# A change to a kernel

A Trainium2 kernel in raw Bass. Each change is traced through the code before it is run; then its result is given, and at the end why.

## The inputs

From the reference program:

~~~python
D_MODEL = 1024
BATCH = 1
SEQ = 512
DEPTH = 2
N_MIXERS = 3
N_A = len(range(0, DEPTH, N_MIXERS))
N_B = len(range(1, DEPTH, N_MIXERS))
N_C = len(range(2, DEPTH, N_MIXERS))
N_SUBLAYERS = 3
N_MOD = 3
CONV_WIDTH = 31
N_HEADS = 16
HEAD_DIM = D_MODEL // N_HEADS
Q_BLOCK = 128
POOL_WINDOWS = (2, 4, 8, 16)
POOL_GROUPS = len(POOL_WINDOWS)
POOL_GROUP_DIM = D_MODEL // POOL_GROUPS
D_FF = ((8 * D_MODEL // 3 + 127) // 128) * 128
EPS = 1e-6
kernel_name = "hybrid_conv_stickbreak_pool_macaron"
_drawn_inputs = setup_inputs
def setup_inputs(seed: int = 0) -> dict:
    key = jax.random.key(seed)
    ks = jax.random.split(key, 26)
    n = lambda k, shape, s: jax.random.normal(k, shape, jnp.float32) * s
    D, F, G = D_MODEL, D_FF, POOL_GROUP_DIM
    return {
        "x": n(ks[0], (BATCH, SEQ, D), 1.0),
        "c": n(ks[1], (BATCH, D), 1.0),
        "cond_w": n(ks[2], (D, D), D ** -0.5),
        "cond_b": n(ks[3], (D,), 0.02),
        "ada_w": n(ks[4], (DEPTH, D, N_SUBLAYERS * N_MOD * D), 0.1 * D ** -0.5),
        "ada_b": n(ks[5], (DEPTH, N_SUBLAYERS * N_MOD * D), 0.02),
        "norm_g": 1.0 + n(ks[6], (DEPTH, N_SUBLAYERS, D), 0.02),
        "ffn_w1": n(ks[7], (DEPTH, 2, D, F), D ** -0.5),
        "ffn_w3": n(ks[8], (DEPTH, 2, D, F), D ** -0.5),
        "ffn_w2": n(ks[9], (DEPTH, 2, F, D), F ** -0.5),
        "a_w_in": n(ks[10], (N_A, D, 2 * D), D ** -0.5),
        "a_b_in": n(ks[11], (N_A, 2 * D), 0.02),
        "a_dw": n(ks[12], (N_A, CONV_WIDTH, D), CONV_WIDTH ** -0.5),
        "a_dw_b": n(ks[13], (N_A, D), 0.02),
        "a_ln_g": 1.0 + n(ks[14], (N_A, D), 0.02),
        "a_ln_b": n(ks[15], (N_A, D), 0.02),
        "a_w_out": n(ks[16], (N_A, D, D), D ** -0.5),
        "a_b_out": n(ks[17], (N_A, D), 0.02),
        "b_w_qkv": n(ks[18], (N_B, D, 3 * D), D ** -0.5),
        "b_q_g": 1.0 + n(ks[19], (N_B, HEAD_DIM), 0.02),
        "b_k_g": 1.0 + n(ks[20], (N_B, HEAD_DIM), 0.02),
        "b_w_o": n(ks[21], (N_B, D, D), D ** -0.5),
        "p_w": n(ks[22], (N_C, POOL_GROUPS, G, G), G ** -0.5),
        "p_b": n(ks[23], (N_C, POOL_GROUPS, G), 0.02),
        "p_scale": 1.0 + n(ks[24], (N_C, D), 0.1),
    }
def setup_inputs(seed=0):
    import zlib
    import numpy as np
    out = dict(_drawn_inputs(seed))
    spreads = {}
    factors = {'cond_b': 8.0,
     'a_b_in': 4.394,
     'a_ln_g': 4.194,
     'a_ln_b': 4.71,
     'a_b_out': 2.816,
     'b_q_g': 8.0,
     'b_k_g': 22.63}
    for name, (base, spread) in spreads.items():
        noise = np.random.default_rng([zlib.crc32(name.encode()), seed]).standard_normal(out[name].shape)
        drawn = base * np.exp(spread * noise) if base else spread * noise
        out[name] = __import__('jax').numpy.asarray(drawn.astype(out[name].dtype))
    for name, factor in factors.items():
        out[name] = (out[name] * factor).astype(out[name].dtype)
    return out
~~~

## The kernel

This version passes the check below. Parts that the changes do not touch are left out, as marked.

~~~python
from contextlib import ExitStack
import numpy as np
import concourse.bass as bass
# ... lines 4 to 9 stand in the diff
S = 512
D = 1024
F = 2816
KD = D // P
KF = F // P
HF = KF // 2
W = 31
TP = [8] * 6 + [11, 16]
TG = [9] * 6 + [6, 3]
TV = [31 - p - g for p, g in zip(TP, TG)]
NPROD = 8
HEADS = 16
HD = D // HEADS
# ... lines 23 to 28 stand in the diff
NFFN = 4
PIECE = [slice(512, 1280), slice(0, 512)]
QL = S + (S - P) + P + (S - 2 * P)
N_UP = [0, 50, 88, 142]
# ... lines 33 to 40 left out
for _name, _n in (("norm_g", 6 * KD), ("ada_b", 2 * 9 * KD), ("cond_b", KD), ("c", KD), ("b_in", 2 * KD),
                  ("dw_b", KD), ("ln_g", KD), ("ln_b", KD), ("b_out", KD), ("qk_g", 2)):
# ... lines 43 to 51 left out
def trunk(nc, x_in, up_in, down_in, mix_in, ada_in, vec_in, dw_in, con_in, ind_in, sel_in, out):
    ctx = ExitStack()
    with ctx:
        def sb(name, shape, dt=F32):
            return ctx.enter_context(nc.sbuf_tensor(name, shape, dt))
        def sem(name):
            return ctx.enter_context(nc.semaphore(name))
        x = sb("x", [P, KD, S])
        h_hi = sb("h_hi", [P, KD, S], F32R)
        h_lo = sb("h_lo", [P, KD, S], F32R)
        act_tmp = sb("act_tmp", [P, 2, S])
        with nc.sbuf_tensor("sq_tmp", [P, 2, S], F32) as sq_tmp:
            pass
        parts = sb("parts", [P, 2, S], F32R)
        ss = sb("ss", [P, S])
# ... lines 67 to 75 left out
        e_pre = sb("e_pre", [P, KD])
        e_col = sb("e_col", [P, KD])
        gs = sb("gs", [P, KD])
        gb = sb("gb", [P, KD])
# ... lines 80 to 85 stand in the diff
        wsp = [w0, None]
        with ExitStack() as scope:
            def ov(name, shape, dt=F32):
                return scope.enter_context(nc.sbuf_tensor(name, shape, dt))
# ... lines 90 to 92 left out
            g_hi = ov("g_hi", [P, KF, S], F32R)
            g_lo = ov("g_lo", [P, KF, S], F32R)
# ... lines 95 to 97 left out
        with ExitStack() as scope:
            ov("pad_b", [P, 4 * SLAB])
            v = ov("v", [P, KD, S])
            u = ov("u", [P, 2, S + W - 1])
            u_hi = ov("u_hi", [P, 2, S + W - 1], F32R)
            u_lo = ov("u_lo", [P, 2, S + W - 1], F32R)
            v_odd = ov("v_odd", [P, S])
            v_pool = ov("v_pool", [P, 2, S])
            v_sum = ov("v_sum", [P, S])
            prod = ov("prod", [P, NPROD, S])
# ... lines 108 to 110 left out
            dw_lo = ov("dw_lo", [P, KD, W])
        with ExitStack() as scope:
            qk_s = ov("qk_s", [P, 2, 4, S], F32R)
            sp_hi = ov("sp_hi", [P, QL], F32R)
# ... lines 115 to 126 stand in the diff
            sel = ov("sel", [32, KD, P], F32R)
            y = ov("y", [32, 4, S])
            y_hi = ov("y_hi", [32, S], F32R)
            y_lo = ov("y_lo", [32, S], F32R)
# ... lines 131 to 133 left out
        ps = ctx.enter_context(nc.psum_tensor("ps", [P, 8, S], F32))
        pair = [[ps[:, 0, :], ps[:, 1, :]], [ps[:, 2, :], ps[:, 3, :]]]
        down_ps = [ps[:, 4, :], ps[:, 5, :]]
        row = ps[:, 6, :]
        ada_ps = ps[:, 7, 0:8]
        mean_row = ps[:, 7, :]
        zps = ps[:, :, :].rearrange("p b s -> p (b s)")
# ... lines 141 to 150 left out
        lo_done = sem("lo_done")
        slab_done = sem("slab_done")
# ... lines 153 to 205 left out
        ind_done = sem("ind_done")
        yv_done = sem("yv_done")
        ysq_done = sem("ysq_done")
        yn_step = sem("yn_step")
# ... lines 210 to 228 stand in the diff
        block = ctx.enter_context(nc.Block())
        def vcol(name, i, n=1):
            return vec[:, VEC[name] + i:VEC[name] + i + n]
        def mod(layer, sub, which, i=0, n=KD):
            at = ((layer * 3 + sub) * 3 + which) * KD + i
            return mods[:, at:at + n]
        def f32(ap):
            return ap.bitcast(F32)
        def z_of(t, p):
            base = 3 * S * (t % 2)
            return zps[:, base + PIECE[p].start:base + PIECE[p].stop]
        def spread_bank(b):
            return down_ps[b % 2] if b < KD or b >= 14 else ps[:, 6 + b % 2, :]
# ... lines 242 to 252 left out
        def _(sp):
            def load(n, src, cols=SLAB):
                if n >= 2:
                    sp.wait_ge(lo_done, n - 1)
                sp.dma_start(raw[n % 2][:, 0:cols], src).then_inc(raw_s[n % 2], 16)
# ... lines 258 to 323 left out
            sp.wait_ge(cum_done, 2 * HEADS)
# ... lines 325 to 334 left out
        def _(pool):
# ... lines 336 to 350 left out
            def acc_lows(j, n):
                with pool.Fori(0, n) as i:
                    pool.wait_ge(acch_done, i + (N_SPLIT[j] + 1))
                    pool.tensor_tensor(acc_lo, ada_acc[:, :], f32(acc_hi), ALU.subtract).then_inc(accl_done, 1)
# ... lines 355 to 368 left out
            def tap_matrices(c):
                if c >= 2:
                    pool.wait_ge(tapp_done, c - 1)
                for part, weight in ((0, f32(dw_hi[:, c, W - TP[c]:])), (1, dw_lo[:, c, W - TP[c]:])):
                    pool.tensor_tensor(
# ... lines 374 to 376 left out
                        ALU.mult).then_inc(tapw_done, 1)
# ... lines 378 to 398 left out
                pool.tensor_tensor(ss[:, :], a, prod[:, c, :], ALU.add).then_inc(ss_step, 1)
            for m in range(3, 6):
                for c in range(KD):
                    squares(m, c)
# ... lines 403 to 424 stand in the diff
        @block.scalar
        def _(act):
            def hi(n, cols=SLAB):
                act.wait_ge(raw_s[n % 2], 16 * (n // 2 + 1))
                if n >= 2:
                    act.wait_ge(slab_done, n - 1)
                act.activation(wsp[n % 2][:, 0, 0:cols], raw[n % 2][:, 0:cols], ACT.Copy).then_inc(hi_done, 1)
# ... lines 432 to 439 left out
            def table():
                act.wait_ge(ones_done, 2)
                act.activation(st[:, 20:21], ones[:, 0:1], ACT.Sqrt)
            def root(m):
                act.wait_ge(stat_done, m + 1)
                act.activation(st[:, 4:8], row[:, 0:4], ACT.Sqrt, bias=eps_col, scale=1.0 / D) \
                    .then_inc(sqrt_done, 1)
            def h_his(m, layer, sub):
                for c in range(KD):
                    act.wait_ge(t_done, KD * m + c + 1)
                    shift = mod(layer, sub, 0, c, 1)
                    if c % 2:
                        act.activation(t_buf(c), t_buf(c), ACT.Identity, bias=shift).then_inc(hsum_done, 1)
                        act.wait_ge(hsum_done, h_odd_parts(m) + c // 2 + 1)
                        act.activation(h_hi[:, c, :], t_buf(c), ACT.Copy).then_inc(hhi_done, 1)
                    else:
                        act.activation(h_hi[:, c, :], t_buf(c), ACT.Identity, bias=shift).then_inc(hhi_done, 1)
            def up_step(j, i, s, split=True, ada=False):
                n = N_UP[j] + 2 * i + s
                if ada and s == 0:
                    act.wait_ge(ada_step, 8 * (Q_FFN[j] + i) + (STEP0 - 48))
                    act.activation(acc_hi, ada_acc[:, :], ACT.Copy).then_inc(acch_done, 1)
                act.wait_ge(slab_done, n + 1)
                act.activation(act_tmp[:, s, :], pair[s][0], ACT.Silu).then_inc(silu_done, 1)
                act.wait_ge(g_full, KF * j + 2 * i + s + 1)
                act.activation(g_hi[:, 2 * i + s, :], act_tmp[:, s, :], ACT.Copy).then_inc(ghi_done, 1)
                if split:
                    act.wait_ge(raw_s[s], 16 * (N_UP[j] // 2 + 2) + 16 * i)
                    act.activation(wsp[s][:, 0, :], raw[s][:, :], ACT.Copy).then_inc(hi_done, 1)
# ... lines 469 to 509 left out
            for c in range(KD):
                act.wait_ge(slab_done, N_CONV + c + 1)
# ... lines 512 to 514 left out
                act.activation(u_hi[:, c % 2, W - 1:], u[:, c % 2, W - 1:], ACT.Copy).then_inc(uhi_done, 1)
# ... lines 516 to 532 left out
            for c in range(KD):
                act.wait_ge(t_done, KD * 2 + c + 1)
                act.activation(t_buf(c), t_buf(c), ACT.Silu, scale=vcol("ln_g", c),
                               bias=vcol("ln_b", c)).then_inc(yact_done, 1)
                act.wait_ge(yact_done, c + 1)
                act.activation(h_hi[:, c, :], t_buf(c), ACT.Copy).then_inc(hhi_done, 1)
# ... lines 539 to 560 left out
            for s in range(12):
                if s < 11:
                    hi(N_QKV + s + 2)
                if s < 8:
                    for c in (2 * s, 2 * s + 1):
                        act.wait_ge(qk_done, c + 1)
                        if c >= 2:
                            act.wait_ge(ind_done, c - 1)
                        act.activation(sq_tmp[:, c % 2, :], qk[:, c, :], ACT.Square).then_inc(qksq_done, 1)
# ... lines 570 to 593 stand in the diff
                if t == 0:
# ... lines 595 to 616 stand in the diff
            h_his(6, 1, 2)
            ffn(3, None, None, last=True)
        @block.vector
        def _(dve):
            def lo(n, cols=SLAB):
                dve.wait_ge(hi_done, n + 1)
                dve.tensor_tensor(wsp[n % 2][:, 1, 0:cols], raw[n % 2][:, 0:cols], f32(wsp[n % 2][:, 0, 0:cols]), ALU.subtract) \
                    .then_inc(lo_done, 1)
            def ada_half(q, s, buf, acc, rows=4):
                for k in range(rows):
                    a = (sum(START_ROWS[:q]) if isinstance(q, int) and q < 6 else 8 * q + (STEP0 - 48)) + 4 * s + k
                    col = 4 * s + k
                    w = e_col[:, col:col + 1] if not isinstance(q, int) or q >= 2 else vcol("c", col)
                    if s == 0 and k == 0:
                        dve.tensor_scalar(acc, buf[:, k, :], w, None, ALU.mult).then_inc(ada_step, 1)
                    else:
                        dve.wait_ge(ada_step, a)
                        dve.scalar_tensor_tensor(out=acc, in0=buf[:, k, :], scalar=w, in1=acc, op0=ALU.mult,
# ... lines 635 to 643 left out
            def factor(m):
                vv, sd, y0, y1 = st[:, 0:4], st[:, 4:8], st[:, 8:12], st[:, 16:20]
                dve.wait_ge(sqrt_done, m + 1)
                dve.tensor_scalar(vv, row[:, 0:4], 1.0 / D, EPS, ALU.mult, ALU.add).then_inc(vec_step, 1)
                dve.reciprocal(y0, sd).then_inc(vec_step, 1)
                dve.wait_ge(vec_step, 4 * m + 2)
                dve.tensor_tensor(y1, y0, y0, ALU.mult).then_inc(vec_step, 1)
# ... lines 651 to 658 left out
                for part in range(2):
                    if part == 1:
                        dve.tensor_tensor(y0, sd, f32(st_r[:, :]), ALU.subtract).then_inc(facr_step, 1)
                    dve.wait_ge(facr_step, 2 * m + part + 1)
                    dve.tensor_tensor(
# ... lines 664 to 666 left out
                        ALU.mult).then_inc(rdiag_done, 1)
            def h_lows(m, layer, sub):
                dve.wait_ge(mod_done, 2 + 18 * layer + 6 * sub + 4)
                dve.scalar_tensor_tensor(out=gs[:, :], in0=mod(layer, sub, 1), scalar=1.0,
                                         in1=vcol("norm_g", (3 * layer + sub) * KD, KD), op0=ALU.add,
                                         op1=ALU.mult).then_inc(gs_done, 1)
# ... lines 673 to 676 left out
                for c in range(0, KD, 2):
                    for b in (c, c + 1):
# ... lines 679 to 682 left out
                        dve.scalar_tensor_tensor(out=t_buf(b), in0=x[:, b, :], scalar=gs[:, b:b + 1],
                                                 in1=row, op0=ALU.mult, op1=ALU.mult).then_inc(t_done, 1)
# ... lines 685 to 688 left out
            def gate(layer, sub, k, factor_):
                dve.wait_ge(mod_done, 2 + 18 * layer + 6 * sub + 6)
                dve.tensor_scalar(gt[:, :], mod(layer, sub, 2), 1.0, factor_, ALU.add, ALU.mult).then_inc(gate_done, 1)
                dve.wait_ge(gate_done, k)
            def x_add(d, src):
                dve.scalar_tensor_tensor(out=x[:, d, :], in0=src, scalar=gt[:, d:d + 1], in1=x[:, d, :],
                                         op0=ALU.mult, op1=ALU.add).then_inc(x_done, 1)
            def up_step(j, i, s, ada, split=True, take=True):
# ... lines 697 to 699 left out
                dve.tensor_tensor(act_tmp[:, s, :], act_tmp[:, s, :], pair[s][1], ALU.mult).then_inc(g_full, 1)
                dve.wait_ge(ghi_done, f + 1)
                dve.tensor_tensor(g_lo[:, 2 * i + s, :], act_tmp[:, s, :], f32(g_hi[:, 2 * i + s, :]),
                                  ALU.subtract).then_inc(g_done, 1)
# ... lines 704 to 774 left out
            dve.tensor_tensor(dw_lo[:, :, :], dw[:, :, :], f32(dw_hi[:, :, :]), ALU.subtract).then_inc(dws_done, 1)
            for b in range(2):
                dve.memset(u[:, b, 0:W - 1], 0.0)
                dve.memset(f32(u_hi[:, b, 0:W - 1]), 0.0)
                last = dve.memset(f32(u_lo[:, b, 0:W - 1]), 0.0)
                last.then_inc(pad_done, 1)
# ... lines 781 to 805 left out
            for c in range(KD):
                dve.wait_ge(sig_done, c + 1)
                dve.scalar_tensor_tensor(out=u[:, c % 2, W - 1:], in0=pair[c % 2][0], scalar=vcol("b_in", c),
                                         in1=act_tmp[:, c % 2, :], op0=ALU.add, op1=ALU.mult).then_inc(u_done, 1)
                dve.wait_ge(uhi_done, c + 1)
                dve.tensor_tensor(u_lo[:, c % 2, W - 1:], u[:, c % 2, W - 1:], f32(u_hi[:, c % 2, W - 1:]),
                                  ALU.subtract).then_inc(ulo_done, 1)
# ... lines 813 to 839 left out
            for c in range(KD + 1):
                if c < KD:
                    if c >= 4:
                        dve.wait_ge(h_done, h_parts(2) + c - 3)
                    dve.tensor_tensor(t_buf(c), v[:, c, :], row, ALU.mult).then_inc(t_done, 1)
# ... lines 845 to 850 left out
            dve.tensor_tensor(gb[:, :], gt[:, :], vcol("b_out", 0, KD), ALU.mult).then_inc(gb_done, 1)
# ... lines 852 to 855 left out
            for i in range(4):
# ... lines 857 to 860 left out
                for b in range(2):
                    if b == 0 and i >= 1:
                        dve.wait_ge(half_done, i)
                    else:
                        dve.wait_ge(slab_done, N_OUT + i + 1)
                    x_add(2 * i + b, pair[i % 2][b])
# ... lines 867 to 869 left out
            h_lows(4, 1, 0)
            lo(N_UP[2] + 1)
            ffn(2, 4, 1, 0, N_QKV)
# ... lines 873 to 878 stand in the diff
                dve.wait_ge(ind_done, KD * (g + 1))
                dve.tensor_scalar(y[:, 0, :], ps[0:32, 6 + g, :], 1.0 / HD, EPS, ALU.mult, ALU.add).then_inc(yv_done, 1)
                dve.wait_ge(ysq_done, g + 1)
                dve.reciprocal(y[:, 2, :], y[:, 1, :]).then_inc(yn_step, 1)
                dve.wait_ge(yn_step, 4 * g + 1)
                dve.tensor_tensor(y[:, 3, :], y[:, 2, :], y[:, 2, :], ALU.mult).then_inc(yn_step, 1)
                dve.wait_ge(yn_step, 4 * g + 2)
                dve.scalar_tensor_tensor(out=y[:, 3, :], in0=y[:, 3, :], scalar=-0.5, in1=y[:, 0, :], op0=ALU.mult,
                                         op1=ALU.mult).then_inc(yn_step, 1)
                dve.wait_ge(yn_step, 4 * g + 3)
                dve.scalar_tensor_tensor(out=y[:, 3, :], in0=y[:, 3, :], scalar=1.5, in1=y[:, 2, :], op0=ALU.add,
                                         op1=ALU.mult).then_inc(yn_step, 1)
                dve.wait_ge(yn_step, 4 * g + 4)
                if g == 1:
                    dve.wait_ge(bc_done, KD)
                dve.tensor_copy(y_hi[:, :], y[:, 3, :]).then_inc(y_done, 1)
                dve.wait_ge(y_done, 2 * g + 1)
# ... lines 896 to 915 stand in the diff
                    head_factors(0)
                if s == 8:
                    head_factors(1)
# ... lines 919 to 921 left out
            def split_qk(c):
                b = c % 2
                if c >= 2:
# ... lines 925 to 978 stand in the diff
                    lo(N_WO + i + 2)
                elif i == 2:
                    lo(N_UP[3])
                for b in range(2):
                    if b == 0 and i >= 1:
                        dve.wait_ge(half_done, 3 + i)
                    else:
                        dve.wait_ge(slab_done, N_WO + i + 1)
                    x_add(2 * i + b, pair[i % 2][b])
            h_lows(6, 1, 2)
            lo(N_UP[3] + 1)
            ffn(3, 6, 1, 2, None, last=True)
        @block.tensor
        def _(pe):
            def triple(dst, a_hi_, a_lo_, b_hi_, b_lo_, start, stop):
                pe.matmul(dst, a_hi_, b_hi_, start=start, stop=False, skip_group_check=True)
                pe.matmul(dst, a_hi_, b_lo_, start=False, stop=False, skip_group_check=True)
                return pe.matmul(dst, a_lo_, b_hi_, start=False, stop=stop, skip_group_check=True)
            def two_chunks(slot, banks, m=None, between=None):
                w = wsp[slot]
                for k in range(KD):
                    if k == 2 and between:
                        between()
                    at = [slice((2 * k + b) * P, (2 * k + b + 1) * P) for b in range(2)]
                    if m is None:
                        for b in range(2):
                            last = triple(banks[b], w[:, 0, at[b]], w[:, 1, at[b]], h_hi[:, k, :], h_lo[:, k, :],
# ... lines 1006 to 1016 left out
                    for b in range(2):
                        last = pe.matmul(banks[b], w[:, 0, at[b]], h_lo[:, k, :], start=False, stop=(k == KD - 1),
                                         skip_group_check=True)
                return last
            def two_chunks_in_turn(slot, banks):
                w = wsp[slot]
                for b in range(2):
                    for k in range(KD):
                        at = slice((2 * k + b) * P, (2 * k + b + 1) * P)
                        last = triple(banks[b], w[:, 0, at], w[:, 1, at], h_hi[:, k, :], h_lo[:, k, :],
                                      k == 0, k == KD - 1)
                    last.then_inc((half_done, slab_done)[b], 1)
# ... lines 1029 to 1031 left out
            def sums(m):
                def add(src, first, sem_):
                    for c in range(4):
                        last = pe.matmul(row[:, c:c + 1], src[:, c * P:(c + 1) * P], ones[:, 0:1],
                                         start=(first and c == 0), stop=(not first or m == 2), skip_group_check=True)
                    if sem_ is not None:
                        last.then_inc(sem_, 1)
# ... lines 1039 to 1051 left out
            def ada_reduce(q, acc):
                pe.wait_ge(ada_step, 8 * q + (STEP0 - 40))
                for c in range(4):
                    last = pe.matmul(ada_ps[:, 2 * c:2 * c + 1], acc[:, c * P:(c + 1) * P], ones[:, 0:1], start=True, stop=True)
                last.then_inc(ada_sum, 1)
            def ada_reduce_split(n):
                pe.wait_ge(accl_done, n)
                for c in range(4):
                    at = slice(c * P, (c + 1) * P)
                    pe.matmul(ada_ps[:, 2 * c:2 * c + 2], acc_hi[:, at], ones_r[:, 0:2], start=True, stop=False)
                    last = pe.matmul(ada_ps[:, 2 * c:2 * c + 2], acc_lo[:, at], ones_r[:, 0:2], start=False, stop=True)
                last.then_inc(ada_sum, 1)
            def start_group(q, between=None):
# ... lines 1065 to 1070 left out
                for c in range(4):
                    for k in range(START_ROWS[q] - 4, 4):
                        b = e_col[:, 4 + k:5 + k] if q >= 2 else vcol("c", 4 + k)
                        last = pe.matmul(ada_ps[:, 2 * c:2 * c + 1], w[:, k, c * P:(c + 1) * P], b,
                                         start=(c == 0 and k == START_ROWS[q] - 4), stop=False, skip_group_check=True)
                last.then_inc(start_pe, 1)
# ... lines 1077 to 1079 left out
                for c in range(4):
                    last = pe.matmul(ada_ps[:, 2 * c:2 * c + 1], act_tmp[:, q % 2, c * P:(c + 1) * P], ones[:, 0:1],
                                     start=False, stop=True, skip_group_check=True)
                last.then_inc(ada_sum, 1)
            def up_step(j, i, s, m, ada):
                pe.wait_ge(lo_done, N_UP[j] + 2 * i + s + 1)
                reduce_ = (lambda: ada_reduce_split(N_SPLIT[j] + i)) if ada and s == 1 else None
                two_chunks(s, pair[s], m, reduce_).then_inc(slab_done, 1)
            def ffn(j, m):
# ... lines 1089 to 1099 left out
                with pe.Fori(0, KD // 2) as i:
                    for s in range(2):
                        for half in range(2):
                            pe.wait_ge(lo_done, N_DOWN[j] + 4 * i + 2 * s + half + 1)
                            pe.wait_ge(g_done, KF * j + HF * (half + 1))
                            w = wsp[half]
                            for k in range(HF):
                                at = slice(k * P, (k + 1) * P)
                                f = HF * half + k
                                last = triple(down_ps[s], w[:, 0, at], w[:, 1, at], g_hi[:, f, :], g_lo[:, f, :],
                                              f == 0, f == KF - 1)
                            last.then_inc(slab_done, 1)
# ... lines 1112 to 1124 left out
            def conv_in(c):
# ... lines 1126 to 1128 left out
                two_chunks(c % 2, pair[c % 2], 1 if c == 0 else None).then_inc(slab_done, 1)
            def conv_taps(c):
# ... lines 1131 to 1135 left out
                for t in range(TP[c]):
                    at = slice(t * P, (t + 1) * P)
                    u0 = W - TP[c] + t
                    last = triple(down_ps[c % 2], w[:, 0, at], w[:, 1, at], u_hi[:, c % 2, u0:u0 + S],
                                  u_lo[:, c % 2, u0:u0 + S], t == 0, t == TP[c] - 1)
                last.then_inc(tapp_done, 1)
# ... lines 1142 to 1151 left out
            for i in range(4):
# ... lines 1153 to 1155 left out
                if i == 0:
                    two_chunks(0, pair[0], 2).then_inc(slab_done, 1)
                else:
                    two_chunks_in_turn(i % 2, pair[i % 2])
# ... lines 1160 to 1164 left out
            def head_sums(c):
                pe.wait_ge(con_s, 48)
                pe.wait_ge(qksq_done, c + 1)
                pe.matmul(ps[0:32, 6 + c // KD, :], ind[:, c % KD, :], sq_tmp[:, c % 2, :], start=(c % KD == 0),
# ... lines 1169 to 1175 left out
                pe.matmul(spread_bank(b), w, y_lo[:, :], start=False, stop=True).then_inc(bc_done, 1)
            for s in range(12):
                n = N_QKV + s
                pe.wait_ge(lo_done, n + 1)
                if s < 8:
                    two_chunks(s % 2, pair[s % 2], 5 if s == 0 else None).then_inc(slab_done, 1)
                else:
                    w = wsp[s % 2]
                    for c in range(4):
                        dst = pair[s % 2][c // 2][:, 256 * (c % 2):256 * (c % 2) + 256]
                        for k in range(KD):
                            at = slice(2 * P * k, 2 * P * (k + 1))
                            cols = slice(P * c, P * (c + 1))
                            last = triple(dst, h_hi[:, k, cols], h_lo[:, k, cols], w[:, 0, at], w[:, 1, at],
                                          k == 0, k == KD - 1)
                    last.then_inc(slab_done, 1)
                if 1 <= s <= 8:
                    head_sums(2 * s - 2)
                    head_sums(2 * s - 1)
                if s >= 5:
                    for b in range(2 * (s - 5), 2 * (s - 5) + 2):
                        head_spread(b)
# ... lines 1198 to 1267 stand in the diff
                                  k == 0, k == KD - 1)
            last.then_inc(slab_done, 1)
            for i in range(1, 4):
                pe.wait_ge(lo_done, N_WO + i + 1)
                if i >= 2:
                    pe.wait_ge(x_done, 4 * KD + 2 * (i - 1))
                two_chunks_in_turn(i % 2, pair[i % 2])
            stats(6)
            ffn(3, 6)
def kernel(**inputs):
# ... lines 1278 to 1280 left out
    def cols(v):
        return np.ascontiguousarray(v.reshape(-1, P).T)
    def slabs(w, rows, width):
        w = w.reshape(-1, w.shape[-2] // (rows * P), rows, P, w.shape[-1] // width, width)
        return w.transpose(0, 4, 1, 3, 2, 5).reshape(-1, P, rows * width)
    up = np.stack([a["ffn_w1"].reshape(NFFN, KD, P, KF, P), a["ffn_w3"].reshape(NFFN, KD, P, KF, P)], axis=4)
    up = up.transpose(0, 3, 2, 1, 4, 5).reshape(NFFN * KF, P, SLAB)
    down = slabs(a["ffn_w2"].reshape(NFFN, F, D), HF, P)
# ... lines 1289 to 1300 left out
    con = np.stack([np.eye(P), np.where(i[:, None] >= i[None, :], NEG, 0.0),
# ... lines 1302 to 1320 left out
~~~

## The check

Each version is built for the chip and then run in the instruction-level simulator with its race detector on. The run must end, and the outputs must be finite and agree with the reference within bounds. A version can fail by a data race, a semaphore race, a deadlock, NaN or inf, wrong values, a read of memory that it has not written, or a refusal by the build. The simulator fills memory that was never written with NaN and refuses most reads of bytes that still belong to an earlier tile.

## Change 1, to the kernel above

~~~diff
--- before.py
+++ after.py
@@ -4,6 +4,7 @@
 from concourse import mybir
 F32 = mybir.dt.float32
 F32R = mybir.dt.float32r
+U32 = mybir.dt.uint32
 ALU = mybir.AluOpType
 ACT = mybir.ActivationFunctionType
 P = 128
@@ -23,6 +24,7 @@
 EPS = 1e-6
 EXP_LN_SET = 6
 NEG = -1.0e30
+SIGNLESS = 0x7FFFFFFF
 SLAB = KD * 2 * P
 DOWN = HF * P
 GW = 512
@@ -80,6 +82,7 @@
         gt = sb("gt", [P, KD])
         st = sb("st", [P, 24])
         eps_col = st[:, 22:23]
+        q_gain = st[:, 23:24]
         raw0 = sb("raw0", [P, SLAB])
         w0 = sb("w0", [P, 2, SLAB], F32R)
         raw = [raw0, None]
@@ -115,12 +118,9 @@
             ov("pad_c", [P, 3 * SLAB - 2 * 4 * S - QL])
             sp_abs = ov("sp_abs", [P, 2, QL])
             sp_lo = ov("sp_lo", [P, QL], F32R)
-            a_hi = ov("a_hi", [P, QL], F32R)
-            a_lo = ov("a_lo", [P, QL], F32R)
-            a_f = ov("a_f", [P, QL])
+            a_f = ov("a_f", [P, 4, QL])
             qk = ov("qk", [P, 2 * KD, S])
-            v_hi = ov("v_hi", [P, 4, D], F32R)
-            v_lo = ov("v_lo", [P, 4, D], F32R)
+            v_f = ov("v_f", [P, 4, D])
             con = ov("con", [P, 4, P], F32R)
         with ExitStack() as scope:
             ov("pad_d", [P, 3 * SLAB])
@@ -210,19 +210,18 @@
         y_done = sem("y_done")
         bc_done = sem("bc_done")
         qkn_done = sem("qkn_done")
-        vhi_done = sem("vhi_done")
-        vlo_done = sem("vlo_done")
-        qks_step = sem("qks_step")
+        vf_done = sem("vf_done")
+        qg_done = sem("qg_done")
+        qkhi_done = sem("qkhi_done")
+        qklo_done = sem("qklo_done")
         z_done = sem("z_done")
         ln_step = sem("ln_step")
         sp_done = sem("sp_done")
         sphi_done = sem("sphi_done")
-        splo_b_done = sem("splo_b_done")
-        splo_a_done = sem("splo_a_done")
+        abs_done = sem("abs_done")
+        splo_done = sem("splo_done")
         cum_done = sem("cum_done")
         a_done = sem("a_done")
-        ahi_done = sem("ahi_done")
-        alo_done = sem("alo_done")
         av_done = sem("av_done")
         ohi_done = sem("ohi_done")
         o_done = sem("o_done")
@@ -403,22 +402,16 @@
                 h_odds(m)
                 if m < 5:
                     acc_lows(m - 2, min(Q_BODIES[m - 2], 10))
-            def sp_low(t):
-                pool.wait_ge(sphi_done, 2 * t + 1)
-                if t >= 1:
-                    pool.wait_ge(cum_done, 2 * t)
-                pool.tensor_tensor(sp_lo[:, PIECE[0]], sp_abs[:, t % 2, PIECE[0]], f32(sp_hi[:, PIECE[0]]),
-                                   ALU.subtract).then_inc(splo_b_done, 1)
-            def a_low(t):
-                pool.wait_ge(ahi_done, t + 1)
-                if t >= 1:
-                    pool.wait_ge(av_done, t)
-                pool.tensor_tensor(a_lo[:, :], a_f[:, :], f32(a_hi[:, :]), ALU.subtract).then_inc(alo_done, 1)
-            for t in range(HEADS):
-                sp_low(t)
-                if t >= 1:
-                    a_low(t - 1)
-            a_low(HEADS - 1)
+            def split_low(c):
+                b = c % 2
+                pool.wait_ge(qkhi_done, 2 * c + 1)
+                pool.tensor_tensor(qk_s[:, b, 1, :], qk[:, c, :], f32(qk_s[:, b, 0, :]), ALU.subtract) \
+                    .then_inc(qklo_done, 1)
+                pool.wait_ge(qkhi_done, 2 * c + 2)
+                pool.tensor_tensor(qk_s[:, b, 3, :], qk[:, KD + c, :], f32(qk_s[:, b, 2, :]), ALU.subtract) \
+                    .then_inc(qklo_done, 1)
+            for c in range(KD):
+                split_low(c)
             for c in range(KD):
                 squares(6, c)
             h_odds(6)
@@ -570,24 +563,21 @@
                 else:
                     act.wait_ge(slab_done, N_QKV + s + 1)
                     for b in range(2):
-                        act.activation(v_hi[:, 2 * b:2 * b + 2, 256 * (s - 8):256 * (s - 7)],
+                        act.activation(v_f[:, 2 * b:2 * b + 2, 256 * (s - 8):256 * (s - 7)],
                                        pair[s % 2][b].rearrange("p (c n) -> p c n", c=2), ACT.Copy) \
-                            .then_inc(vhi_done, 1)
+                            .then_inc(vf_done, 1)
                 if s == 4:
                     y_root(0)
                 if s == 8:
                     y_root(1)
-            def o_high(t):
-                act.wait_ge(av_done, t + 1)
-                q = slice(HD * (t % 2), HD * (t % 2) + HD)
-                act.activation(h_hi[q, t // 2, :], ps[q, 6 + t % 2, :], ACT.Copy).then_inc(ohi_done, 1)
-            def weights(t):
-                for p in range(2):
-                    act.wait_ge(cum_done, 2 * t + p + 1)
-                    if t >= 1 and p == 0:
-                        act.wait_ge(ahi_done, t)
-                        act.wait_ge(alo_done, t)
-                    act.activation(a_f[:, PIECE[p]], z_of(t, p), ACT.Exp).then_inc(a_done, 1)
+            def o_high(c):
+                act.wait_ge(av_done, c + 1)
+                act.activation(h_hi[:, c, :], ps[:, 6 + c % 2, :], ACT.Copy).then_inc(ohi_done, 1)
+            def weights(t, p):
+                act.wait_ge(cum_done, 2 * t + p + 1)
+                if t >= 4 and p == 0:
+                    act.wait_ge(av_done, t // 2 - 1)
+                act.activation(a_f[:, t % 4, PIECE[p]], z_of(t, p), ACT.Exp).then_inc(a_done, 1)
             act.add_instruction(mybir.InstLoadActFuncSet(
                 name=nc.get_next_instruction_name(), engine=mybir.EngineType.Activation, act_func_set_id=EXP_LN_SET))
             for t in range(HEADS):
@@ -595,22 +585,25 @@
                     act.wait_ge(bc_done, 2 * KD)
                 for p in range(2):
                     w = sp_abs[:, t % 2, PIECE[p]]
-                    act.wait_ge(z_done, 2 * t + p + 1)
-                    if t >= 2:
-                        act.wait_ge((splo_b_done, splo_a_done)[p], t - 1)
-                    act.activation(w, z_of(t, p), ACT.Abs).then_inc(ln_step, 1)
-                    act.wait_ge(ln_step, 6 * t + 3 * p + 1)
+                    if p == 0:
+                        act.wait_ge(z_done, 2 * t + 1)
+                        if t >= 2:
+                            act.wait_ge(splo_done, 2 * (t - 2) + 1)
+                        act.activation(w, z_of(t, 0), ACT.Abs).then_inc(ln_step, 1)
+                        act.wait_ge(ln_step, 5 * t + 1)
+                    else:
+                        act.wait_ge(abs_done, t + 1)
                     act.activation(w, w, ACT.Exp, scale=-1.0).then_inc(ln_step, 1)
-                    act.wait_ge(ln_step, 6 * t + 3 * p + 2)
+                    act.wait_ge(ln_step, 5 * t + 2 * p + 2)
                     act.activation(w, w, ACT.Ln, bias=ones[:, 0:1]).then_inc(ln_step, 1)
-                if t >= 1:
-                    weights(t - 1)
-                if t >= 2:
-                    o_high(t - 2)
-            weights(HEADS - 1)
-            o_high(HEADS - 2)
+                    if t >= 1:
+                        weights(t - 1, p)
+                if t % 2 and t >= 3:
+                    o_high((t - 3) // 2)
+            for p in range(2):
+                weights(HEADS - 1, p)
             hi(N_WO + 1)
-            o_high(HEADS - 1)
+            o_high(KD - 1)
             table()
             out_steps(N_WO, 6, N_UP[3])
             root(6)
@@ -873,6 +866,8 @@
             h_lows(5, 1, 1)
             lo(N_QKV + 1)
             dve.wait_ge(con_s, 48)
+            dve.tensor_scalar(q_gain, vcol("qk_g", 0), HD ** -0.5, None, ALU.mult).then_inc(qg_done, 1)
+            dve.wait_ge(qg_done, 1)
             dve.tensor_copy(con[:, :, :], con_f[:, :, :]).then_inc(conr_done, 1)
             dve.tensor_copy(sel[:, :, :], sel_f[:, :, :]).then_inc(conr_done, 1)
             def head_factors(g):
@@ -896,20 +891,14 @@
                 dve.tensor_tensor(y_lo[:, :], y[:, 3, :], f32(y_hi[:, :]), ALU.subtract).then_inc(y_done, 1)
             def normalise(b):
                 dve.wait_ge(bc_done, b + 1)
-                dve.scalar_tensor_tensor(out=qk[:, b, :], in0=qk[:, b, :], scalar=vcol("qk_g", b // KD),
+                dve.scalar_tensor_tensor(out=qk[:, b, :], in0=qk[:, b, :], scalar=vcol("qk_g", 1) if b >= KD else q_gain,
                                          in1=spread_bank(b), op0=ALU.mult, op1=ALU.mult).then_inc(qkn_done, 1)
             for s in range(12):
                 n = N_QKV + s
-                dve.wait_ge(slab_done, n + 1)
                 if s < 8:
+                    dve.wait_ge(slab_done, n + 1)
                     for b in range(2):
                         dve.tensor_copy(qk[:, 2 * s + b, :], pair[s % 2][b]).then_inc(qk_done, 1)
-                else:
-                    for b in range(2):
-                        dve.wait_ge(vhi_done, 2 * (s - 8) + b + 1)
-                        at = (slice(None), slice(2 * b, 2 * b + 2), slice(256 * (s - 8), 256 * (s - 7)))
-                        dve.tensor_tensor(v_lo[at], pair[s % 2][b].rearrange("p (c n) -> p c n", c=2),
-                                          f32(v_hi[at]), ALU.subtract).then_inc(vlo_done, 1)
                 if s < 11:
                     lo(n + 2)
                 if s == 4:
@@ -925,54 +914,40 @@
                     dve.wait_ge(z_done, 4 * c - 4)
                 if c <= 1:
                     dve.wait_ge(qkn_done, (KD + 1, 2 * KD)[c])
-                dve.tensor_scalar(qk_s[:, b, 0, :], qk[:, c, :], HD ** -0.5, None, ALU.mult).then_inc(qks_step, 1)
-                dve.tensor_copy(qk_s[:, b, 2, :], qk[:, KD + c, :]).then_inc(qks_step, 1)
-                dve.wait_ge(qks_step, 4 * c + 1)
-                dve.scalar_tensor_tensor(out=qk_s[:, b, 1, :], in0=qk[:, c, :], scalar=HD ** -0.5,
-                                         in1=f32(qk_s[:, b, 0, :]), op0=ALU.mult, op1=ALU.subtract) \
-                    .then_inc(qks_step, 1)
-                dve.wait_ge(qks_step, 4 * c + 2)
-                dve.tensor_tensor(qk_s[:, b, 3, :], qk[:, KD + c, :], f32(qk_s[:, b, 2, :]), ALU.subtract) \
-                    .then_inc(qks_step, 1)
+                dve.tensor_copy(qk_s[:, b, 0, :], qk[:, c, :]).then_inc(qkhi_done, 1)
+                dve.tensor_copy(qk_s[:, b, 2, :], qk[:, KD + c, :]).then_inc(qkhi_done, 1)
+            def magnitude(t):
+                dve.wait_ge(z_done, 2 * t + 2)
+                dve.tensor_scalar(sp_abs[:, t % 2, PIECE[1]].bitcast(U32), z_of(t, 1).bitcast(U32), SIGNLESS, None,
+                                  ALU.bitwise_and).then_inc(abs_done, 1)
             def softplus(t, p):
                 w = sp_abs[:, t % 2, PIECE[p]]
-                dve.wait_ge(ln_step, 6 * t + 3 * p + 3)
+                dve.wait_ge(ln_step, 5 * t + 2 * p + 3)
                 dve.scalar_tensor_tensor(out=w, in0=z_of(t, p), scalar=0.0, in1=w, op0=ALU.max, op1=ALU.add) \
                     .then_inc(sp_done, 1)
                 dve.wait_ge(sp_done, 2 * t + p + 1)
                 if t >= 1:
                     dve.wait_ge(cum_done, 2 * t)
                 dve.tensor_copy(sp_hi[:, PIECE[p]], w).then_inc(sphi_done, 1)
-                if p == 1:
-                    dve.wait_ge(sphi_done, 2 * t + 2)
-                    dve.tensor_tensor(sp_lo[:, PIECE[1]], w, f32(sp_hi[:, PIECE[1]]), ALU.subtract) \
-                        .then_inc(splo_a_done, 1)
-            def a_high(t):
-                dve.wait_ge(a_done, 2 * t + 2)
-                if t >= 1:
-                    dve.wait_ge(av_done, t)
-                dve.tensor_copy(a_hi[:, :], a_f[:, :]).then_inc(ahi_done, 1)
-            def o_low(t):
-                q = slice(HD * (t % 2), HD * (t % 2) + HD)
-                dve.wait_ge(ohi_done, t + 1)
-                dve.tensor_tensor(h_lo[q, t // 2, :], ps[q, 6 + t % 2, :], f32(h_hi[q, t // 2, :]), ALU.subtract) \
+                dve.wait_ge(sphi_done, 2 * t + p + 1)
+                dve.tensor_tensor(sp_lo[:, PIECE[p]], w, f32(sp_hi[:, PIECE[p]]), ALU.subtract).then_inc(splo_done, 1)
+            def o_low(c):
+                dve.wait_ge(ohi_done, c + 1)
+                dve.tensor_tensor(h_lo[:, c, :], ps[:, 6 + c % 2, :], f32(h_hi[:, c, :]), ALU.subtract) \
                     .then_inc(o_done, 1)
             split_qk(0)
             normalise(14)
             normalise(15)
             for t in range(HEADS):
+                magnitude(t)
                 softplus(t, 0)
                 softplus(t, 1)
-                if t >= 1:
-                    a_high(t - 1)
-                if t >= 2:
-                    o_low(t - 2)
                 if t % 2 == 0 and t // 2 + 1 < KD:
                     split_qk(t // 2 + 1)
-            a_high(HEADS - 1)
-            o_low(HEADS - 2)
+                if t % 2 and t >= 3:
+                    o_low((t - 3) // 2)
             lo(N_WO + 1)
-            o_low(HEADS - 1)
+            o_low(KD - 1)
             gate(1, 1, 5, 1.0)
             for i in range(4):
                 if i < 2:
@@ -1198,70 +1173,69 @@
             at_key = [0, S, 2 * S, 2 * S - P]
             def span(base, c, q0):
                 return slice(base + at_key[c] + q0 - P * c, base + at_key[c] + S - P * c)
-            def logits(t):
+            def logits(t, p):
                 base = 3 * S * (t % 2)
+                blocks = ((1, 3, 2), (0,))[p]
                 c2, half = t // 2, t % 2
                 rows = slice(HD * half, HD * half + HD)
-                pe.wait_ge(qks_step, 4 * c2 + 4)
+                pe.wait_ge(qklo_done, 2 * c2 + 2)
                 if t == 1:
                     pe.wait_ge(qkn_done, 2 * KD)
                 if t == 0:
                     pe.wait_ge(conr_done, 2)
-                    pe.wait_ge(vlo_done, 8)
-                for p, blocks in enumerate(((1, 3, 2), (0,))):
-                    if t >= 2:
-                        pe.wait_ge(a_done, 2 * (t - 2) + p + 1)
+                    pe.wait_ge(vf_done, 8)
+                if t >= 2:
+                    pe.wait_ge(a_done, 2 * (t - 2) + p + 1)
+                for c in blocks:
+                    pe.matmul(zps[:, base + at_key[c]:base + at_key[c] + P], con[:, 0, :], con[:, 1, :],
+                              start=(c != 3), stop=False, skip_group_check=True)
+                for c in blocks:
+                    keys = slice(P * c, P * (c + 1))
+                    seen = slice(P * c, S)
+                    last = triple(zps[:, span(base, c, P * c)], qk_s[rows, c2 % 2, 2, keys],
+                                  qk_s[rows, c2 % 2, 3, keys], qk_s[rows, c2 % 2, 0, seen],
+                                  qk_s[rows, c2 % 2, 1, seen], False, False)
+                last.then_inc(z_done, 1)
+            def suffix(t, p):
+                base = 3 * S * (t % 2)
+                blocks = ((1, 2, 3), (0,))[p]
+                for part in (sp_hi, sp_lo):
+                    pe.wait_ge(sphi_done if part is sp_hi else splo_done, 2 * t + p + 1)
                     for c in blocks:
-                        pe.matmul(zps[:, base + at_key[c]:base + at_key[c] + P], con[:, 0, :], con[:, 1, :],
-                                  start=(c != 3), stop=False, skip_group_check=True)
-                    for c in blocks:
-                        keys = slice(P * c, P * (c + 1))
-                        seen = slice(P * c, S)
-                        last = triple(zps[:, span(base, c, P * c)], qk_s[rows, c2 % 2, 2, keys],
-                                      qk_s[rows, c2 % 2, 3, keys], qk_s[rows, c2 % 2, 0, seen],
-                                      qk_s[rows, c2 % 2, 1, seen], False, False)
-                    last.then_inc(z_done, 1)
-            def suffix(t):
-                base = 3 * S * (t % 2)
-                for p, blocks in enumerate(((1, 2, 3), (0,))):
-                    for part in (sp_hi, sp_lo):
-                        if part is sp_hi:
-                            pe.wait_ge(sphi_done, 2 * t + p + 1)
-                        else:
-                            pe.wait_ge((splo_b_done, splo_a_done)[p], t + 1)
-                        for c in blocks:
-                            for later in range(c, 4):
-                                last = pe.matmul(zps[:, span(base, c, P * later)],
-                                                 con[:, 2 if later == c else 3, :],
-                                                 part[:, span(0, later, P * later)],
-                                                 start=False, stop=(part is sp_lo), skip_group_check=True)
-                    last.then_inc(cum_done, 1)
-            def values(t):
-                c2 = t // 2
-                cols = slice(P * c2, P * (c2 + 1))
-                pe.wait_ge(ahi_done, t + 1)
-                pe.wait_ge(alo_done, t + 1)
-                if t >= 2:
-                    pe.wait_ge(o_done, t - 1)
+                        for later in range(c, 4):
+                            last = pe.matmul(zps[:, span(base, c, P * later)],
+                                             con[:, 2 if later == c else 3, :],
+                                             part[:, span(0, later, P * later)],
+                                             start=False, stop=(part is sp_lo), skip_group_check=True)
+                last.then_inc(cum_done, 1)
+            def values(c2):
+                pe.wait_ge(a_done, 4 * c2 + 4)
+                if c2 >= 2:
+                    pe.wait_ge(o_done, c2 - 1)
                 for c in range(4):
-                    last = triple(ps[:, 6 + t % 2, P * c:S], v_hi[:, c, cols], v_lo[:, c, cols],
-                                  a_hi[:, span(0, c, P * c)], a_lo[:, span(0, c, P * c)], c == 0, c == 3)
+                    for half in range(2):
+                        cols = slice(P * c2 + HD * half, P * c2 + HD * (half + 1))
+                        last = pe.matmul(ps[HD * half:HD * half + HD, 6 + c2 % 2, P * c:S], v_f[:, c, cols],
+                                         a_f[:, (2 * c2 + half) % 4, span(0, c, P * c)], start=(c == 0), stop=(c == 3),
+                                         skip_group_check=True)
                 last.then_inc(av_done, 1)
             head_spread(14)
             head_spread(15)
-            logits(0)
+            for p in range(2):
+                logits(0, p)
             for t in range(HEADS):
-                if t + 1 < HEADS:
-                    logits(t + 1)
-                suffix(t)
-                if t >= 1:
-                    values(t - 1)
+                for p in range(2):
+                    if t + 1 < HEADS:
+                        logits(t + 1, p)
+                    suffix(t, p)
+                if t % 2 == 0 and t >= 2:
+                    values(t // 2 - 1)
             pe.wait_ge(lo_done, N_WO + 1)
             pe.wait_ge(a_done, 2 * (HEADS - 1))
             for k in range(KD):
                 if k == KD - 1:
-                    values(HEADS - 1)
-                pe.wait_ge(o_done, 2 * k + 2)
+                    values(KD - 1)
+                pe.wait_ge(o_done, k + 1)
                 for b in range(2):
                     at = slice((2 * k + b) * P, (2 * k + b + 1) * P)
                     last = triple(pair[0][b], wsp[0][:, 0, at], wsp[0][:, 1, at], h_hi[:, k, :], h_lo[:, k, :],
~~~

### Trace

1. Hunks in order.
- `U32`, `SIGNLESS`: new constants.
- `q_gain = st[:, 23:24]`: a new name for a column of `st`.
- Overlay: `a_hi`, `a_lo` go, `a_f` gets 4 slots, and `v_hi`/`v_lo` become fp32 `v_f`.
- Semaphores: `vf_done`, `qg_done`, `qkhi_done`, `qklo_done`, `abs_done`, `splo_done` replace seven others.
- GpSimd: `sp_low` and `a_low` go; `split_low` writes `qk_s` parts 1 and 3.
- ScalarE: V evacuation goes to `v_f`; `o_high` takes a pair of heads; `weights` goes per piece; Abs stays for piece 0 only.
- VectorE, start: `q_gain` is written; `normalise` uses it.
- VectorE, `s` loop: for s >= 8 the `slab_done` wait, the `vhi_done` waits and `v_lo` go, and only `lo(n + 2)` remains.
- VectorE, heads: `split_qk` only copies; `magnitude`, both low halves of softplus and a per-pair `o_low` follow.
- TensorE: `logits` and `suffix` per piece; `values` per pair, in fp32, with 64-column outputs.

2. Space and `q_gain`. `a_f` goes from 3 arrays of QL to 4, which adds 1280 × 4 = 5120 B. V goes from 8·D to 4·D words, which removes 16384 B. The overlay shrinks. `st` has 24 columns, so column 23 exists; the printed users are 0:12, 16:20, 20:21 and 22. `dve.wait_ge(qg_done, 1)` precedes every `normalise`, so the gain is complete when read.

3. `split_low`. Does it read a half-written high part? Copies for chunk c give `qkhi_done` 2c+1 and 2c+2, and GpSimd waits on exactly those. TensorE waits `qklo_done` 2·c2+2: 2 at c2=0, 8 at c2=3, 16 at c2=7. For the slot's reuse at c=2, VectorE waits `z_done` 4, which is after head 1 used slot 0, and that head had waited for the lows. This closes for c=2 and equally for c=7 (`z_done` 24, head 11).

4. `magnitude`. Operands are PSUM in, SBUF out, both 4-byte, on VectorE: legal. In raw-bit mode the Trainium skill's page on DVE scalar operands makes an immediate a raw 32-bit pattern, so the mask clears the sign if the builder passes the integer through; that encoding is not visible. Is `sp_abs[:, t % 2, PIECE[1]]` free? Its last readers at t-2 are in `softplus(t-2, 1)`. `softplus(t-1, .)` waited `cum_done` 2(t-1), and `suffix(t-2, 1)` had waited `splo_done` 2(t-2)+2. That closes the reuse.

5. Counts of `ln_step`: three at p=0 and two at p=1, five per head. At t=0: Abs 1, Exp 2, Ln 3, Exp 4, Ln 5. The waits are 5t+1, 5t+2, 5t+3 and, for p=1, 5t+4, 5t+5. They match; at t=15 the last is 80. For the Abs of piece 0, `splo_done` 2(t-2)+1 is the low of that piece two heads back.

6. `a_f` slots. `weights(4, 0)` rewrites slot 0 and waits `av_done` 1, the count of `values(0)`, which read slots 0 and 1. `weights(15, 0)` rewrites slot 3 and waits 6, so `values(5)` with heads 10 and 11 is done. `values(c2)` waits `a_done` 4·c2+4, both pieces of head 2·c2+1. The spans are 0:512, 512:896, 1024:1280 and 896:1024, and together the pieces cover 0:1280. Nothing unwritten is read.

7. `values` outputs. Half 0 writes partitions 0:64, half 1 64:128, of bank 6 + c2%2. Does the second start erase the first half? The PSUM page says the bits clear per bank and written quadrant, so quadrants 0-1 and 2-3 are separate. Both operands are fp32. Bank reuse waits `o_done` c2-1, which is `o_low(c2-2)`. Closed.

8. Deadlock in the head loops. `values(0)` at t=2 needs `a_done` 4, from `weights(1, 1)` in ScalarE's t=2 pass. That pass needs `z_done` 6 and `abs_done` 3, from `logits(2, .)`, issued at TensorE's t=1. `cum_done` 4 comes from `suffix(1, 1)`, also before. At the end, `values(7)` needs `a_done` 32 from the loop after `HEADS`, with no wait back on TensorE's later work. `o_high(6)` at t=15 needs `av_done` 7, and `values(6)` stands at t=14. No cycle.

9. The V evacuation. In the old code, VectorE at s did: wait `vhi_done`, read `pair[s % 2]` for `v_lo`, then `lo(n + 2)`. TensorE's slab s+2 begins with `pe.wait_ge(lo_done, n + 1)`, so that low also said that both banks had been evacuated. Now the chain is `lo(n + 2)` <- `hi_done` N_QKV+s+3 <- ScalarE's `hi(N_QKV + s + 2)`. That `hi` is the first instruction of ScalarE's pass s, and the two copies of `pair[s % 2]` into `v_f` come after it. Who tells TensorE that the copies ended before slab s+2 starts?

10. s=8 against s=10 (`pair[0]`, banks 0 and 1). The copies are followed on ScalarE by `y_root(1)`. `head_factors(1)` waits `ysq_done` 2, and the spreads of b >= 8 need its factors; TensorE issues `head_spread(8)` at s=9, before slab 10. The waits inside `head_spread` are left out, but its operand for those heads is that `y_lo`. The ScalarE queue is strict FIFO by the Trainium skill, so this pair is covered by chance.

11. s=9 against s=11 (`pair[1]`, banks 2 and 3). ScalarE pass 9: `hi(N_QKV + 11)`, then the copies giving `vf_done` 3 and 4. TensorE for slab 11 waits `lo_done` N_QKV+12, from `lo(N_QKV + 11)` in VectorE pass 9, which needs only that `hi`. The next ScalarE signal after the copies is `hi(N_QKV + 12)`, used by `lo` in VectorE pass 10, which slab 11 does not wait for. Could `head_spread(10)` or `(11)` supply the order? They need the factors, from before pass 9, and banks 6 and 7 freed by `normalise(8)` and `(9)`. The placement of those is in omitted lines, but a natural place in pass 9 is still after `lo(N_QKV + 11)` only and needs nothing of ScalarE's copies. `y_root` has no third call, and squares stop at s=7. The only TensorE wait on `vf_done` is for 8, in `logits` at t = 0, after slab 11.

12. So TensorE's first matmul of slab 11, with start, into bank 2 and the ScalarE read of bank 2 have no edge between them. In time, slab 10's 96 matmuls usually lie between, so values may come out right, yet the detector asks for an order. The PSUM page calls for a semaphore guard by bank × quadrant between two engines.

13. The tail. Chunk waits `o_done` k+1 match `o_low(k)`. Bank 0-1 writes after `a_done` 30 touch head 14's region, whose weights are read; head 15 sits in banks 3-5. Closed.

14. Weighing. The counts, slots, operands and the head loops hold. The mask immediate carries a small risk of wrong values or refusal. The lost evacuation order for slab 9 against slab 11 is met earlier and holds on the printed waits for every schedule; only an omitted wait could hide it. The forecast is a data race on the PSUM banks of `pair[1]`.

Verdict before the run: it fails with a data race (chance of passing: 21 in 100).

### Result

The version failed with a data race.

~~~text
PsumBankConflict: PSUM bank conflict (core 0): PE WRITE(ps) and the earlier Activation READ(ps) both use PSUM bank 2, partitions 0-31, and nothing orders them: the earlier instruction is Activation instruction #535 and engine PE is only synchronized with Activation instructions through #534.
Prior Instruction I-1998 : ACT Activation wait:S[slab_done]>=136 out=[dt.float32@v_f_set+256:[[4096, 128], [1024, 2], [1, 256]]] in=[dt.float32@ps_set+1024:[[4096, 128], [1, 512]], 0, 1, 0] func=ActivationFunctionType.Copy  update:S[vf_done]++1
Current Instruction I-7664 :  PE Matmult wait:S[lo_done]>=138 out=[dt.float32@ps_set+1024:[[4096, 128], [1, 256]]] in=[dt.float32r@w1_set:[[4096, 128], [1, 256]], dt.float32r@h_hi_set:[[4096, 128], [1, 128]]] start_tensor_calc=True stop_tensor_calc=False tile_size=(128, 128) tile_position=(0, 0) 
~~~

## Trying a fix

Step 11 found this fault. Activation #535 is the first pass-9 copy into `v_f` (`slab_done` 136), reading bank 2; slab 11 (`lo_done` 138) rewrites it, synchronized only through #534. Guarding slabs 10 and 11 with `vf_done` also replaces step 10's chance order.

~~~diff
--- before.py
+++ after.py
@@ -1156,4 +1156,6 @@
                     two_chunks(s % 2, pair[s % 2], 5 if s == 0 else None).then_inc(slab_done, 1)
                 else:
+                    if s >= 10:
+                        pe.wait_ge(vf_done, 2 * (s - 9))
                     w = wsp[s % 2]
                     for c in range(4):
~~~

Each pass gives two `vf_done` increments, so slab 10 waits for 2 and slab 11 for 4: both copies out of the pair being rewritten. Those copies need only slabs 8 and 9 and the earlier `y_root(1)`, so no cycle appears. The head loops have not been reached by the check in order; the integer mask in `magnitude` and column 23 of `st` are the remaining risks. Passing is likely. Chance of passing: 77 in 100.

The patched version passed the check.

The pass bears out the cause: with the wait, slab 11 follows both pass-9 copies, and the head loops also pass, in the simulator and not on a chip. The patch cures the fault. It asks slightly more than the rule: slab 11 writes bank 2 before bank 3, so its first matmuls need only `vf_done` 3, the copy out of bank 2, and a wait for 4 could stand before `c == 2`. The s=10 wait was not tested alone. The forecast's "need only slabs 8 and 9" is too narrow: `hi(N_QKV + 11)` also waits `raw_s`. Waiting `vf_done` on VectorE before `lo(n + 2)` would also serve.

## Why change 1 failed

Before the change, VectorE waited `vhi_done` and read the banks for `v_lo` ahead of `lo(n + 2)`, so TensorE's wait on `lo_done` also covered both reads.

The deciding rule is from the Trainium skill's PSUM page: two engines on one bank and quadrant need a semaphore guard. On a chip an overlap raises `PSUM_COLLISION` and spoils the read, and a late copy would read the next slab's sums.

The trace in hindsight. The forecast of a data race was right, and step 11 decided it. Step 1 is wrong in two details that do not bear on the fault: besides `lo(n + 2)`, VectorE's loop keeps `head_factors(1)` at s = 8 and the `normalise` calls, and has no `lo` at s = 11, and in `values` it is the `v_f` operand that has 64 columns, while each output has 64 partitions. Step 10 rested on the left-out bodies of `head_spread` and `y_root`; that the checker let slab 10 pass likely bears it out, and the patched version waits there too. Step 11 guessed where `normalise(8)` and `normalise(9)` stand; the message confirms that they supplied no such edge. The immediate left open in step 4 is settled for the build and the simulator, since the patched version keeps `magnitude` and passes; it was not run on a chip.

To carry over. When a change drops a wait, or a read of a PSUM bank, that stood before a semaphore increment, check whether a later writer of that bank relied on that increment, and whether every remaining reader is still ordered before that writer.
